# A change to a kernel

A Trainium2 kernel in Tile. Each change is traced through the code before it is run; then its result is given, and at the end why.

## The inputs

From the reference program:

~~~python
D_MODEL = 1024
BATCH = 1
SEQ = 512
DEPTH = 2
N_MEM = 256
EPS = 1e-6
HEAD_DIM = 128
RET_HEADS = D_MODEL // (2 * HEAD_DIM)
RET_DK = HEAD_DIM
RET_DV = HEAD_DIM
RET_CHUNK = 128
ROPE_BASE = 10000.0
HG_HEADS = D_MODEL // (2 * HEAD_DIM)
HG_DK = HEAD_DIM
HG_DV = HEAD_DIM
HG_CHUNK = 64
F_FLOOR = 1e-6
DSA_HEADS = D_MODEL // HEAD_DIM
DSA_HD = HEAD_DIM
DSA_BRANCHES = ((128, 1), (512, 4), (2048, 16))
DSA_BLOCK = 128
REL_BUCKETS = 32
REL_MAX_DIST = 2048
XA_HEADS = 4
XA_HD = D_MODEL // XA_HEADS
D_FF = ((8 * D_MODEL // 3 + 127) // 128) * 128
CONV_W = 3
N_EVEN = (DEPTH + 1) // 2
N_ODD = DEPTH // 2
EV_SIZES = (RET_HEADS * RET_DK, RET_HEADS * RET_DK, RET_HEADS * RET_DV, RET_HEADS * RET_DV,
            HG_HEADS * HG_DK, HG_HEADS * HG_DK, HG_HEADS * HG_DV, HG_HEADS * HG_DV)
EV_IN = sum(EV_SIZES)
EV_OUT = RET_HEADS * RET_DV + HG_HEADS * HG_DV
OD_IN = 3 * DSA_HEADS * DSA_HD
OD_OUT = DSA_HEADS * DSA_HD
_drawn_inputs = setup_inputs
def setup_inputs(seed: int = 0) -> dict:
    key = jax.random.key(seed)
    ks = iter(jax.random.split(key, 32))
    def nrm(shape, scale):
        return jax.random.normal(next(ks), shape, jnp.float32) * scale
    def gain(shape):
        return 1.0 + nrm(shape, 0.05)
    out_scale = 0.5
    return {
        'x': nrm((BATCH, SEQ, D_MODEL), 1.0),
        'mem': nrm((BATCH, N_MEM, D_MODEL), 1.0),
        'mix_norm_g': gain((DEPTH, D_MODEL)),
        'ev_w_in': nrm((N_EVEN, D_MODEL, EV_IN), D_MODEL ** -0.5),
        'ev_ret_norm_g': gain((N_EVEN, RET_HEADS, RET_DV)),
        'ev_hg_norm_g': gain((N_EVEN, HG_HEADS, HG_DV)),
        'hg_lb_logits': nrm((DEPTH + 1, HG_HEADS * HG_DK), 0.5),
        'ev_w_out': nrm((N_EVEN, EV_OUT, D_MODEL), out_scale * EV_OUT ** -0.5),
        'od_w_in': nrm((N_ODD, D_MODEL, OD_IN), D_MODEL ** -0.5),
        'od_q_norm_g': gain((N_ODD, DSA_HD)),
        'od_k_norm_g': gain((N_ODD, DSA_HD)),
        'rel_bias': nrm((REL_BUCKETS, DSA_HEADS), 0.5),
        'od_w_out': nrm((N_ODD, OD_OUT, D_MODEL), out_scale * OD_OUT ** -0.5),
        'xa_norm_g': gain((DEPTH, D_MODEL)),
        'xa_mem_norm_g': gain((DEPTH, D_MODEL)),
        'xa_w_q': nrm((DEPTH, D_MODEL, XA_HEADS * XA_HD), D_MODEL ** -0.5),
        'xa_w_kv': nrm((DEPTH, D_MODEL, 2 * XA_HEADS * XA_HD), D_MODEL ** -0.5),
        'xa_q_norm_g': gain((DEPTH, XA_HD)),
        'xa_k_norm_g': gain((DEPTH, XA_HD)),
        'xa_w_o': nrm((DEPTH, XA_HEADS * XA_HD, D_MODEL), out_scale * (XA_HEADS * XA_HD) ** -0.5),
        'ffn_norm_g': gain((DEPTH, D_MODEL)),
        'ffn_w_in': nrm((DEPTH, D_MODEL, 2 * D_FF), D_MODEL ** -0.5),
        'ffn_conv_w': nrm((DEPTH, CONV_W, D_FF), CONV_W ** -0.5),
        'ffn_conv_b': nrm((DEPTH, D_FF), 0.02),
        'ffn_w_out': nrm((DEPTH, D_FF, D_MODEL), out_scale * D_FF ** -0.5),
    }
def setup_inputs(seed=0):
    import zlib
    import numpy as np
    out = dict(_drawn_inputs(seed))
    spreads = {}
    factors = {'ev_ret_norm_g': 5.254,
     'ev_hg_norm_g': 4.963,
     'od_q_norm_g': 8.0,
     'od_k_norm_g': 8.0,
     'xa_norm_g': 8.0,
     'xa_mem_norm_g': 8.0,
     'xa_q_norm_g': 8.0,
     'xa_k_norm_g': 8.0,
     'ffn_conv_b': 6.724}
    for name, (base, spread) in spreads.items():
        noise = np.random.default_rng([zlib.crc32(name.encode()), seed]).standard_normal(out[name].shape)
        drawn = base * np.exp(spread * noise) if base else spread * noise
        out[name] = jnp.asarray(drawn.astype(out[name].dtype))
    for name, factor in factors.items():
        out[name] = (out[name] * factor).astype(out[name].dtype)
    return out
~~~

## The kernel

This version passes the check below. Parts that the changes do not touch are left out, as marked.

~~~python
import heapq
import math
from contextlib import ExitStack
import numpy as np
import concourse.bass as bass
import concourse.tile as tile
from concourse import mybir
from concourse.masks import make_identity
F32 = mybir.dt.float32
F32R = mybir.dt.float32r
U8 = mybir.dt.uint8
AF = mybir.ActivationFunctionType
ALU = mybir.AluOpType
AX = mybir.AxisListType
P = 128
D = 1024
KT = D // P
T = 512
TT = T // P
M = 256
MT = M // P
L = 2
H = 4
DH = 8
XH = 4
FF = 2816
FT = FF // P
EPS = 1e-6
FLOOR = 1e-6
NEG = -1e30
FHALF = FT // 2
WC = 1024
TABLES = {
# ... lines 34 to 39 left out
PCOLS = {}
# ... lines 41 to 48 left out
NPAR = _n
PE, ACT, DVE, POOL, SP = range(5)
CLASSES = {
# ... lines 52 to 68 left out
PARENT = {"x0": "a0", "k0": "a0", "k1": "a1"}
CLOSES = {"k0": ("x0",), "f0": ("k0", "a0"), "a1": ("f0",), "k1": ("f0",), "f1": ("k1", "a1")}
POOLS = ("base", "psum", "dram", "a0", "x0", "k0", "f0", "a1", "k1", "f1")
LAT = {(a, b): 140.0 for a in range(5) for b in range(5)}
# ... lines 73 to 76 left out
    __slots__ = ("cls", "first", "left", "slot", "phys", "writes", "reads", "last", "rank")
    def __init__(self, cls):
        self.cls = cls
        self.first = self.slot = self.phys = None
        self.left = 0
        self.last = 0.0
        self.writes, self.reads = [], []
class View:
    __slots__ = ("val", "idx", "ops")
    def __init__(self, val, idx, ops=()):
        self.val, self.idx, self.ops = val, idx, ops
    def __getitem__(self, key):
        return View(self.val, self.idx[key], self.ops + ((0, key),))
    def split(self, **kw):
        names = list(kw)
        pat = f"p ({' '.join(names)}) -> p {' '.join(names)}"
        known = {n: v for n, v in kw.items() if v}
        shape = [self.idx.shape[0]] + [v or -1 for v in kw.values()]
        return View(self.val, self.idx.reshape(shape), self.ops + ((1, pat, known),))
    def unsqueeze(self, ax):
        return View(self.val, np.expand_dims(self.idx, ax), self.ops + ((2, ax),))
    def bc(self, *shape):
        return View(self.val, np.broadcast_to(self.idx, shape), self.ops + ((3, list(shape)),))
    @property
    def cols(self):
        return int(np.prod(self.idx.shape[1:]))
    @property
    def psum(self):
        return CLASSES[self.val.cls][0] == "psum"
    def mask(self):
        if self.psum or self.val.cls in ("dram", "tabd"):
            return 1
        m = np.zeros(CLASSES[self.val.cls][2], bool)
        m[self.idx[0].ravel()] = True
        return int.from_bytes(np.packbits(m).tobytes(), "big")
    def ap(self):
        a = self.val.phys
        for o in self.ops:
            if o[0] == 0:
                a = a[o[1]]
            elif o[0] == 1:
                a = a.rearrange(o[1], **o[2])
            elif o[0] == 2:
                a = a.unsqueeze(o[1])
            else:
                a = a.broadcast_to(o[1])
        return a
class Op:
    __slots__ = ("i", "eng", "cost", "emit", "vals", "deps", "ndep", "ready", "dma", "pools", "start")
def ap(v):
    return v.ap() if isinstance(v, View) else v
class Program:
    def __init__(self, nc):
        self.nc = nc
        self.ops = []
        self.vals = {c: [] for c in CLASSES}
        self.table, self.table_load, self.table_users = None, None, []
    def new(self, cls, cols=None):
        v = Val(cls)
        self.vals[cls].append(v)
        w = CLASSES[cls][2]
        view = View(v, np.broadcast_to(np.arange(w, dtype=np.int32), (P, w)))
        return view if cols in (None, w) else view[:, :cols]
    def op(self, eng, cost, emit, reads, writes, dma=0, extra=()):
        o = Op()
        o.i, o.eng, o.cost, o.emit, o.dma = len(self.ops), eng, cost, emit, dma
        deps = set(extra)
        o.vals = []
        rd = [(v.val, v.mask()) for v in reads if isinstance(v, View)]
        wr = [(v.val, v.mask()) for v in writes if isinstance(v, View)]
        for val, m in rd + wr:
            deps.update(j for j, mj in val.writes if mj & m)
            if val not in o.vals:
                o.vals.append(val)
                val.left += 1
                if val.first is None:
                    val.first = o.i
        for val, m in wr:
            deps.update(j for j, mj in val.reads if mj & m)
        for val, m in wr:
            val.writes = [e for e in val.writes if e[1] & ~m] + [(o.i, m)]
            val.reads = [e for e in val.reads if e[1] & ~m]
        for val, m in rd:
            val.reads.append((o.i, m))
        deps.discard(o.i)
        o.deps = deps
        o.pools = {CLASSES[v.cls][0] for v in o.vals}
        self.ops.append(o)
        return o
    def mm(self, out, lhs, rhs, start=True, stop=True):
        n = out.cols
        if CLASSES[lhs.val.cls][3] == F32:
            cost = max(n / 0.6, 200.0) + 4
        else:
            cost = max(n / 2.4 + 3, 105.0)
        e = self.nc.tensor
        self.op(PE, cost, lambda: e.matmul(ap(out), ap(lhs), ap(rhs), start=start, stop=stop), [lhs, rhs], [out])
    def mm3(self, out, lhs, rhs, start, stop):
        self.mm(out, lhs[0], rhs[0], start, False)
        self.mm(out, lhs[0], rhs[1], False, False)
        self.mm(out, lhs[1], rhs[0], False, stop)
    def transpose(self, out, in_, ident):
        e = self.nc.tensor
        self.op(PE, 107, lambda: e.transpose(ap(out), ap(in_), ap(ident)), [in_, ident], [out])
    def act(self, out, in_, func, scale=None, bias=None, accum=None):
        ptr = any(isinstance(z, View) for z in (scale, bias, accum))
        cost = 0.833 * in_.cols + (52 if in_.psum else 95) + 93 * ptr
        e = self.nc.scalar
        name = TABLES.get(func)
        extra = ()
        if name is not None:
            if name != self.table:
                ld = self.op(ACT, 1283, lambda: e.preload_act_table_set(name), [], [], extra=self.table_users)
                self.table, self.table_load, self.table_users = name, ld.i, []
            extra = (self.table_load,)
        kw = {k: v for k, v in (("scale", scale), ("bias", bias), ("accum_out", accum)) if v is not None}
        o = self.op(ACT, cost,
                    lambda: e.activation(ap(out), ap(in_), func, **{k: ap(v) for k, v in kw.items()}),
                    [in_, scale, bias], [out, accum], extra=extra)
        if name is not None:
            self.table_users.append(o.i)
    def copy(self, out, in_, scale=None):
        self.act(out, in_, AF.Copy, scale=scale)
    def tt(self, out, a, b, op, eng=DVE):
        e = self.nc.vector if eng == DVE else self.nc.gpsimd
        cost = 1.042 * out.cols + 68 if eng == DVE else 2.39 * out.cols + 5
        self.op(eng, cost, lambda: e.tensor_tensor(ap(out), ap(a), ap(b), op=op), [a, b], [out])
    def ts(self, out, a, s1, s2, op0, op1=None, eng=DVE):
        e = self.nc.vector if eng == DVE else self.nc.gpsimd
        ptr = isinstance(s1, View) or isinstance(s2, View)
        cost = (1.042 if a.psum else 0.76 if ptr else 0.52) * out.cols + 68 if eng == DVE else 1.15 * out.cols + 10
        kw = {} if op1 is None else {"op1": op1}
        self.op(eng, cost, lambda: e.tensor_scalar(ap(out), ap(a), ap(s1), ap(s2), op0=op0, **kw),
                [a, s1, s2], [out])
    def stt(self, out, a, s, b, op0, op1):
        e = self.nc.vector
        self.op(DVE, 1.042 * out.cols + 130,
                lambda: e.scalar_tensor_tensor(ap(out), ap(a), ap(s), ap(b), op0=op0, op1=op1), [a, s, b], [out])
    def add_max(self, out, a, b, accum):
        e = self.nc.vector
        self.op(DVE, 1.042 * out.cols + 68,
                lambda: e.tensor_tensor_reduce(ap(out), ap(a), ap(b), 1.0, -3e38, ALU.add, ALU.max, ap(accum)),
                [a, b], [out, accum])
    def reduce(self, out, in_, op):
        e = self.nc.vector
        self.op(DVE, 1.042 * in_.cols + 68, lambda: e.tensor_reduce(ap(out), ap(in_), axis=AX.X, op=op),
                [in_], [out])
    def recip(self, out, in_):
        e = self.nc.vector
        self.op(DVE, 6.4 * out.cols + 60, lambda: e.reciprocal(ap(out), ap(in_)), [in_], [out])
    def scan(self, out, a, b):
        e = self.nc.vector
        self.op(DVE, 1.042 * out.cols + 68,
                lambda: e.tensor_tensor_scan(ap(out), ap(a), ap(b), 0.0, op0=ALU.mult, op1=ALU.add), [a, b], [out])
    def cpred(self, out, mask, data):
        e = self.nc.vector
        self.op(DVE, 1.042 * out.cols + 68, lambda: e.copy_predicated(ap(out), ap(mask), ap(data)),
                [out, mask, data], [out])
    def vcopy(self, out, in_):
        e = self.nc.vector
        self.op(DVE, 0.52 * out.cols + 68, lambda: e.tensor_copy(ap(out), ap(in_)), [in_], [out])
    def memset(self, out, c, eng=POOL):
        e = self.nc.vector if eng == DVE else self.nc.gpsimd
        self.op(eng, 0.6 * out.cols + 60, lambda: e.memset(ap(out), c), [], [out])
    def load(self, out, src, parts=P):
        e = self.nc.sync
        self.op(SP, 60, lambda: e.dma_start(ap(out), src), [], [out], dma=parts * out.cols * 4)
    def store(self, dst, in_):
        e = self.nc.sync
        self.op(SP, 60, lambda: e.dma_start(dst, ap(in_)), [in_], [], dma=P * in_.cols * 4)
    def schedule(self):
        ops = self.ops
        users = [[] for _ in ops]
        for o in ops:
            o.ndep, o.ready = len(o.deps), 0.0
            for d in o.deps:
                users[d].append(o)
        head = {c: 0 for c in CLASSES}
        for vs in self.vals.values():
            for k, v in enumerate(sorted((v for v in vs if v.first is not None), key=lambda v: v.first)):
                v.rank = k
        free = {c: [(0.0, k) for k in range(CLASSES[c][1])] for c in CLASSES}
        pool_left = {p: sum(p in o.pools for o in ops) for p in POOLS}
        waiting = [[] for _ in range(5)]
        avail = [[] for _ in range(5)]
        for o in ops:
            if not o.ndep:
                heapq.heappush(waiting[o.eng], (0.0, o.i))
        busy = [0.0] * 5
        dma_busy = t = 0.0
        order = []
        def placeable(o):
            fresh = {}
            for v in o.vals:
                if v.slot is None:
                    fresh.setdefault(v.cls, []).append(v.rank)
            for c, ranks in fresh.items():
                if max(ranks) >= head[c] + len(ranks) or sum(f[0] <= t for f in free[c]) < len(ranks):
                    return False
            return not any(pool_left[q] for p in o.pools for q in CLOSES.get(p, ()))
        while len(order) < len(ops):
            moved = False
            for e in range(5):
                if busy[e] > t:
                    continue
                while waiting[e] and waiting[e][0][0] <= t:
                    heapq.heappush(avail[e], heapq.heappop(waiting[e])[1])
                held, o = [], None
                while avail[e] and len(held) < 80:
                    i = heapq.heappop(avail[e])
                    if placeable(ops[i]):
                        o = ops[i]
                        break
                    held.append(i)
                for i in held:
                    heapq.heappush(avail[e], i)
                if o is None:
                    continue
                moved = True
                order.append(o)
                o.start = t
                busy[e] = end = t + o.cost
                if o.dma:
                    end = dma_busy = max(dma_busy, t + 1300) + o.dma / 330.0
                    end += 500
                for v in o.vals:
                    if v.slot is None:
                        place = min(f for f in free[v.cls] if f[0] <= t)
                        free[v.cls].remove(place)
                        v.slot = place[1]
                        head[v.cls] += 1
                    v.last = max(v.last, end)
                    v.left -= 1
                    if not v.left:
                        free[v.cls].append((v.last + 150, v.slot))
                for p in o.pools:
                    pool_left[p] -= 1
                for u in users[o.i]:
                    u.ready = max(u.ready, end + LAT[e, u.eng])
                    u.ndep -= 1
                    if not u.ndep:
                        heapq.heappush(waiting[u.eng], (u.ready, u.i))
            if not moved:
                later = [b for b in busy if b > t] + [w[0][0] for w in waiting if w and w[0][0] > t]
                later += [f[0] for fl in free.values() for f in fl if f[0] > t]
                if not later:
# ... lines 323 to 326 left out
    def emit(self, tc):
        spaces = {"psum": bass.MemoryType.PSUM, "dram": bass.MemoryType.DRAM}
        opened, tiles = [], {}
        def enter(p):
# ... lines 331 to 338 left out
            pool = es.enter_context(tc.tile_pool(name=p, bufs=1, **kw))
            for c, (q, n, w, dt) in CLASSES.items():
                if q == p:
                    rows = 1 if p == "dram" else P
                    for k in range(n):
                        tiles[c, k] = pool.tile([rows, w], dt, name=f"{c}_{k}", tag=f"{c}_{k}")
# ... lines 345 to 356 left out
class Trunk:
    def __init__(self, pr, a):
        self.pr, self.a = pr, a
# ... lines 360 to 374 left out
        self.acc = None
        self.wq = {}
    def col(self, name, i):
        c = PCOLS[name] + i
        return self.par[:, c : c + 1]
    def s(self, cols=None):
        return self.pr.new(self.sc, cols)
    def u(self, cols=None):
        return self.pr.new(f"u{self.l}", cols)
    def tiny(self, cols):
        return self.pr.new("tiny", cols)
    def at(self, cols=None):
        return self.pr.new("at", cols)
    def weights(self, name, i, cols=2 * WC):
        pr = self.pr
        his, los = [], []
        for c in range(0, cols, WC):
            n = min(WC, cols - c)
            raw, hi, lo = pr.new("raw", n), pr.new("whi", n), pr.new("wlo", n)
            pr.load(raw, self.a[name][i][:, c : c + n])
            for q in range(0, n, T):
                e = min(q + T, n)
                pr.copy(hi[:, q:e], raw[:, q:e])
                pr.tt(lo[:, q:e], raw[:, q:e], hi[:, q:e], ALU.subtract)
            his.append(hi)
            los.append(lo)
        return his, los
    def wpair(self, w, c, n):
        q, c = divmod(c, WC)
        return w[0][q][:, c : c + n], w[1][q][:, c : c + n]
    def pair(self, cols=None, cls=None):
        cls = cls or f"r{self.l}"
        return self.pr.new(cls, cols), self.pr.new(cls, cols)
    def split(self, src, hl):
        self.pr.copy(hl[0], src)
        self.pr.tt(hl[1], src, hl[0], ALU.subtract)
        return hl
    def rsqrt(self, ps, out=None):
        pr = self.pr
        n = ps.cols
        lg, y = self.s(n), self.s(n)
        pr.act(lg, ps, AF.Ln, bias=self.eps)
        pr.act(y, lg, AF.Exp, scale=-0.5)
        pr.act(lg, y, AF.Square)
        pr.stt(lg, ps, EPS, lg, ALU.add, ALU.mult)
        pr.ts(lg, lg, -0.5, 1.5, ALU.mult, ALU.add)
        out = y if out is None else out
        pr.tt(out, y, lg, ALU.mult)
        return out
    def rstd_cols(self, acc, nt):
        pr = self.pr
        ps = self.at(4)
        for t in range(nt):
            pr.mm(ps[:, t : t + 1], acc[:, t * P : (t + 1) * P], self.one[:, 0:1])
        ps = ps[:, :nt]
        lg, y = self.tiny(nt), self.tiny(nt)
        pr.act(lg, ps, AF.Ln, bias=self.eps)
        pr.act(y, lg, AF.Exp, scale=-0.5)
        pr.tt(lg, y, y, ALU.mult)
        pr.stt(lg, ps, EPS, lg, ALU.add, ALU.mult)
        pr.ts(lg, lg, -0.5, 1.5, ALU.mult, ALU.add)
        out = self.pr.new("keep", nt)
        pr.tt(out, y, lg, ALU.mult)
        return out
    def square_sum(self, k):
        pr = self.pr
        if k == 0:
            self.acc = pr.new("acc")
            pr.act(self.acc, self.x[k], AF.Square)
            return
        sq = pr.new("gs")
        pr.act(sq, self.x[k], AF.Square)
        pr.tt(self.acc, self.acc, sq, ALU.add, POOL if k < KT - 1 else DVE)
    def split_x(self, k, gname, layer):
        g = self.col(gname, layer * KT + k)
        hi, lo = self.pair(cls="ar")
        self.pr.copy(hi, self.x[k], scale=g)
        self.pr.stt(lo, self.x[k], g, hi, ALU.mult, ALU.subtract)
        return hi, lo
    def rstd(self, cls, need_cols=False, hcls=None):
        ps = self.mean(1024, self.split(self.acc, self.pair(cls=hcls)))
        r = self.rsqrt(ps, self.pr.new(cls))
        return r, self.rstd_cols(self.acc, TT) if need_cols else None
    def squares(self, u, hl):
        sq = self.s(u.cols)
        self.pr.act(sq, u, AF.Square)
        return self.split(sq, hl)
    def mean(self, n, hl):
        ps = self.at(hl[0].cols)
        self.pr.mm(ps, self.ones[n], hl[0], True, False)
        self.pr.mm(ps, self.ones[n], hl[1], False, True)
        return ps
    def proj(self, w, act, m, n=T):
        o = self.pr.new("pj", n)
        for k in range(KT):
            self.pr.mm3(o, self.wpair(w, k * 256 + m * P, P), act[k], k == 0, k == KT - 1)
        return o
    def proj_tok(self, w, act, t):
        o = self.pr.new("pj", 256)
        ts = slice(t * P, (t + 1) * P)
        for k in range(KT):
            hi, lo = act[k]
            self.pr.mm3(o, (hi[:, ts], lo[:, ts]), self.wpair(w, k * 256, 256), k == 0, k == KT - 1)
        return o
    def residual(self, m, ps):
        self.pr.tt(self.x[m], self.x[m], ps, ALU.add)
        self.square_sum(m)
    def out_proj(self, wname, y, order=range(KT)):
        act = {}
        ws = [self.weights(wname, 0), self.weights(wname, 1)]
        pss = [self.pr.new("pj") for _ in range(4)]
        for i, k in enumerate(order):
            act[k] = self.split(y[k], self.pair(cls="ar"))
            for m in range(4):
                self.pr.mm3(pss[m], self.wpair(ws[m // 2], k * 256 + (m % 2) * P, P), act[k], i == 0, i == KT - 1)
        for m in range(4):
            self.residual(m, pss[m])
        for c in range(2, 4):
            w = self.weights(wname, c)
            for m in range(2):
                self.residual(c * 2 + m, self.proj(w, act, m))
    def even_mixer(self):
        pr = self.pr
        w = None
        act = []
        for k in range(KT):
            pr.load(self.x[k], self.a["xT"][k])
            if k == 0:
                w = self.weights("ev_in", 0)
            act.append(self.split_x(k, "mix", 0))
            self.square_sum(k)
        r, rc = self.rstd("u0", True)
        ci = 0
        def chunk():
            nonlocal ci
            ci += 1
            return w if ci == 1 else self.weights("ev_in", ci - 1)
        dec = pr.new("dec")
        cosr, sinr, rmask = (pr.new("cs") for _ in range(3))
        masks = pr.new("mk").split(g=4, t=P)
        mraw = self.s()
        gates = [pr.new("o0") for _ in range(8)]
        rv = [pr.new("rv") for _ in range(TT)]
        gi = [pr.new("gi") for _ in range(TT)]
        fs = [pr.new("fs") for _ in range(H)]
        lb, oml = pr.new("keep", H), pr.new("keep", H)
        c0 = PCOLS["lbl"]
        lg = [self.par[:, c0 + i * H : c0 + (i + 1) * H] for i in range(3)]
        mx, e0, e1, e2 = (self.tiny(H) for _ in range(4))
        pr.tt(mx, lg[0], lg[1], ALU.max)
        pr.tt(mx, mx, lg[2], ALU.max)
        for e, g in ((e0, lg[0]), (e1, lg[1]), (e2, lg[2])):
            pr.tt(e, g, mx, ALU.subtract)
            pr.act(e, e, AF.Exp)
        pr.tt(e1, e1, e2, ALU.add)
        pr.tt(e1, e1, e0, ALU.add)
        pr.recip(e2, e1)
        pr.tt(lb, e0, e2, ALU.mult)
        pr.ts(oml, lb, -1.0, 1.0, ALU.mult, ALU.add)
        for c in range(2):
            w = chunk()
            for m in range(2):
                f = fs[c * 2 + m]
# ... lines 538 to 541 left out
        pr.load(mraw, self.a["hmask"])
        pr.vcopy(masks, mraw.split(g=4, t=P))
        def gate_chunks(base):
            for c in range(2):
                w = chunk()
                for m in range(2):
                    pr.tt(gates[base + c * 2 + m], self.proj(w, act, m), r, ALU.mult)
            for g in gates[base : base + 4]:
                pr.act(g, g, AF.Silu)
        gate_chunks(4)
        for c in range(2):
            w = chunk()
            for t in range(TT):
                pr.copy(gi[t][:, c * 256 : (c + 1) * 256], self.proj_tok(w, act, t), scale=rc[:, t : t + 1])
        for c in range(2):
            w = chunk()
            for m in range(2):
                q = self.u()
                pr.tt(q, self.proj(w, act, m), r, ALU.mult)
                h = c * 2 + m
                self.hgrn_head(h, q, fs[h], gi, gates[4 + h], lb, oml, rmask, masks)
        gate_chunks(0)
        def rv_chunk(c):
            w = chunk()
            for t in range(TT):
                ps = self.proj_tok(w, act, t)
                mu = self.tiny(2)
                pr.reduce(mu, ps.split(h=2, d=P), ALU.add)
                pr.ts(mu, mu, -1.0 / P, None, ALU.mult)
                for h in range(2):
                    pr.ts(rv[t][:, c * 256 + h * P : c * 256 + (h + 1) * P], ps[:, h * P : (h + 1) * P],
                          mu[:, h : h + 1], rc[:, t : t + 1], ALU.add, ALU.mult)
        pr.load(dec, self.a["decay"])
        pr.load(cosr, self.a["cos"])
        pr.load(sinr, self.a["sin"])
        pr.tt(cosr, cosr, r, ALU.mult)
        pr.tt(sinr, sinr, r, ALU.mult)
        dec = dec.split(h=H, t=T)
        rv_chunk(0)
        heads = []
        for h in range(H):
            w = chunk()
            q = self.rope(self.proj(w, act, 0), cosr, sinr)
            k = self.rope(self.proj(w, act, 1), cosr, sinr)
            heads.append(self.ret_head(h, q, k, rv, dec, gates[h]))
            next(heads[h])
            if h == H - 1:
                rv_chunk(1)
            if h < H - 2:
                next(heads[h], None)
        for g in heads:
            next(g, None)
        self.out_proj("ev_out", gates, [4, 5, 6, 7, 0, 1, 2, 3])
    def rope(self, ps, cosr, sinr):
        pr = self.pr
        half = P // 2
        sw, t1 = self.s(), self.s()
        pr.copy(sw[:half], ps[half:])
        pr.copy(sw[half:], ps[:half])
        pr.tt(t1, ps, cosr, ALU.mult)
        pr.tt(sw, sw, sinr, ALU.mult, POOL)
        pr.tt(t1, t1, sw, ALU.add)
        return self.split(t1, self.pair())
    def head_out(self, o, g, gate):
        pr = self.pr
        hl = self.squares(o, self.pair())
        pr.tt(gate, gate, o, ALU.mult)
        r = self.rsqrt(self.mean(128, hl))
        pr.stt(gate, gate, g, r, ALU.mult, ALU.mult)
    def ret_head(self, h, q, k, rv, dec, gate):
        pr = self.pr
        sts = []
        for j in range(TT):
            n = T - j * P
            ps = self.at(n)
            js = slice(j * P, (j + 1) * P)
            pr.mm3(ps, (k[0][:, js], k[1][:, js]), (q[0][:, j * P :], q[1][:, j * P :]), True, True)
            st = self.s(n)
            pr.tt(st, ps, dec[:, h, :n], ALU.mult)
            sts.append(st)
        yield
        o = self.at()
        for j in range(TT):
            pr.mm(o[:, j * P :], rv[j][:, h * P : (h + 1) * P], sts[j], j == 0, j == TT - 1)
        self.head_out(o, self.col("retg", h), gate)
    def hgrn_head(self, h, q, f, gi, gate, lb, oml, rmask, masks):
        pr = self.pr
        pr.ts(f, f, oml[:, h : h + 1], lb[:, h : h + 1], ALU.mult, ALU.add)
        lf, cum, pd = self.s(), self.s(), self.s()
        pr.ts(lf, f, FLOOR, None, ALU.max, eng=POOL)
# ... lines 632 to 637 left out
        def grams(lhs, rhs, gi_):
            ps = self.at()
            for j in range(TT):
                js = slice(j * P, (j + 1) * P)
                pr.mm(ps[:, js], lhs[:, js], rhs[:, js])
            pr.cpred(pd3, masks[:, gi_ : gi_ + 1, :].bc(P, TT, P), ps.split(j=TT, t=P))
        e, xk = self.s(), self.s()
        c3 = cum.split(b=None, s=8)
        pr.tt(e.split(b=None, s=8), c3, c3[:, :, 3:4].bc(P, T // 8, 8), ALU.subtract)
        pr.act(xk, e, AF.Exp, scale=-1.0)
# ... lines 648 to 665 left out
        pr.tt(ks.split(c=None, s=64), last.bc(P, 8, 64), cc, ALU.subtract)
# ... lines 667 to 678 left out
        pr.tt(m2[:, 0:8:7], m2[:, 1:7:5], el[:, 1:7:5], ALU.mult)
        def mul(out, src, m, lo, hi):
            o3, s3 = (t.split(c=None, s=64)[:, lo:hi] for t in (out, src))
            pr.tt(o3, s3, m[:, lo:hi].unsqueeze(2).bc(P, hi - lo, 64), ALU.mult)
# ... lines 683 to 694 left out
        s1, s2 = self.s(256), self.s()
# ... lines 696 to 712 left out
    def rel_table(self):
        pr, nc = self.pr, self.pr.nc
# ... lines 715 to 726 left out
        def store():
            nc.sync.dma_start(flat.val.phys.rearrange("o (h u) -> (o h) u", u=640), ap(tab[:DH]))
        pr.op(SP, 60, store, [tab], [flat], dma=DH * 2560)
        def spread(h, dst):
            def emit():
                src = flat.val.phys[0]
                nc.sync.dma_start(dst.val.phys.rearrange("o (p u) -> (o p) u", u=640),
                                  bass.AP(src.tensor, src.offset + h * 640, [[0, P], [1, 640]]))
            pr.op(SP, 60, emit, [flat], [dst], dma=P * 2560)
        for h in range(DH):
            spread(h, self.reld[h])
    def rel_load(self, h, tb):
        pr, nc = self.pr, self.pr.nc
        def emit():
            src = self.reld[h].val.phys[0]
            nc.sync.dma_start(ap(tb), bass.AP(src.tensor, src.offset + P - 1, [[639, P], [1, T]]))
        pr.op(SP, 60, emit, [self.reld[h]], [tb], dma=P * T * 4)
    def odd_mixer(self, act):
        pr = self.pr
        vp = [[pr.new("kv1") for _ in range(4)] for _ in range(TT)]
        vp = [((v[0], v[1]), (v[2], v[3])) for v in vp]
        ot = [pr.new("o1") for _ in range(DH)]
        qg = pr.new("keep", 1)
        pr.ts(qg, self.col("odq", 0), P ** -0.5, None, ALU.mult)
        r, rc = self.rstd("u1", True)
        def v_chunk(c):
            w = self.weights("od_in", c)
            for t in range(TT):
                ps = self.proj_tok(w, act, t)
                cs = slice(c % 2 * 256, (c % 2 + 1) * 256)
                hi, lo = (v[c // 2][:, cs] for v in vp[t])
                pr.copy(hi, ps, scale=rc[:, t : t + 1])
                pr.stt(lo, ps, rc[:, t : t + 1], hi, ALU.mult, ALU.subtract)
        heads = []
        for h in range(DH):
            w = self.weights("od_in", 4 + h)
            qk = []
            for m, g in enumerate((qg, self.col("odk", 0))):
                u = self.u()
                pr.tt(u, self.proj(w, act, m), r, ALU.mult)
                qk.append((u, self.squares(u, self.pair()), g))
            heads.append(self.dsa_head(h, qk, vp, ot[h]))
            next(heads[h])
            if h % 2 == 0:
                v_chunk(h // 2)
            if h:
                next(heads[h - 1], None)
        next(heads[DH - 1], None)
        self.out_proj("od_out", ot)
    def dsa_head(self, h, qk, vp, ot):
        pr = self.pr
        tb = self.s()
        self.rel_load(h, tb)
        prs = []
        for u, sq, g in qk:
            rn = self.rsqrt(self.mean(128, sq))
            pr.stt(u, u, g, rn, ALU.mult, ALU.mult)
            prs.append(self.split(u, self.pair()))
        q, k = prs
        pa, pb, pc = self.s(), self.s(), self.s()
        pt = [pa[:, 0:P], pb[:, 0 : 2 * P], pa[:, P:], pc]
        for i in range(TT):
            n = (i + 1) * P
            ps = self.at(n)
            qs = slice(i * P, (i + 1) * P)
            pr.mm3(ps, (q[0][:, qs], q[1][:, qs]), (k[0][:, :n], k[1][:, :n]), True, True)
            p = pt[i]
            mx, den = self.tiny(1), self.tiny(1)
            pr.add_max(p, ps, tb[:, (3 - i) * P :], mx)
            pr.ts(mx, mx, -1.0, None, ALU.mult)
            pr.act(p, p, AF.Exp, bias=mx, accum=den)
            pr.recip(den, den)
            pr.ts(p, p, den, None, ALU.mult)
        yield
        parts = []
        for js in ((0,), (1, 3), (2,)):
            n = sum(T - j * P for j in js)
            tp = self.at(n)
            c = 0
            for j in js:
                for i in range(j, TT):
                    pr.transpose(tp[:, c : c + P], pt[i][:, j * P : (j + 1) * P], self.ident)
                    c += P
            hi, lo = self.split(tp, self.pair(n))
            c = 0
            for j in js:
                e = c + T - j * P
                parts.append((j, (hi[:, c:e], lo[:, c:e])))
                c = e
        o = self.at()
        hs = slice(h % 4 * P, (h % 4 + 1) * P)
        for i, (j, pp) in enumerate(parts):
            hi, lo = (v[h // 4][:, hs] for v in vp[j])
            pr.mm3(o[:, j * P :], (hi, lo), pp, i == 0, i == len(parts) - 1)
        pr.copy(ot, o)
    def cross(self, l):
        pr = self.pr
# ... lines 824 to 826 left out
        mact = []
        for k2 in range(KT // 2):
# ... lines 829 to 831 left out
            for u in range(2):
                k = k2 * 2 + u
                g = self.col("xam", l * KT + k)
                us = slice(u * M, (u + 1) * M)
                pr.copy(hi2[:, us], raw[:, us], scale=g)
                pr.stt(lo2[:, us], raw[:, us], g, hi2[:, us], ALU.mult, ALU.subtract)
                mact.append((hi2[:, us], lo2[:, us]))
                if k == 0:
                    pr.act(macc, raw[:, us], AF.Square)
                else:
                    sq = self.s(M)
                    pr.act(sq, raw[:, us], AF.Square)
                    pr.tt(macc, macc, sq, ALU.add, POOL)
        rm = self.rsqrt(self.mean(1024, self.split(macc, self.pair(M))), self.s(M))
        rmc = self.rstd_cols(macc, MT)
        kp = []
        vp = [[self.pair(cls=kvc) for _ in range(2)] for _ in range(MT)]
        def v_chunk(c):
            w = self.weights(f"xa_kv{l}", 4 + c)
            for t in range(MT):
                pv = self.proj_tok(w, mact, t)
                hi, lo = (v[:, c % 2 * 256 : (c % 2 + 1) * 256] for v in vp[t][c // 2])
                pr.copy(hi, pv, scale=rmc[:, t : t + 1])
                pr.stt(lo, pv, rmc[:, t : t + 1], hi, ALU.mult, ALU.subtract)
        for h in range(XH):
            w = self.weights(f"xa_kv{l}", h)
            evac = self.qk_evac(w, mact, rm, M)
            v_chunk(h)
            us = self.qk_norm(evac, "xak", l)
            khi, klo = self.pair(cls=kvc)
            for m in range(2):
                ms = slice(m * M, (m + 1) * M)
                kp.append(self.split(us[m], (khi[:, ms], klo[:, ms])))
        r, _ = self.rstd(f"u{l}")
        act = [self.split_x(k, "xa", l) for k in range(KT)]
        for h in range(XH):
            qu = self.qk_evac(self.weights(f"xa_q{l}", h), act, r, T)
            self.xa_head(h, qu, kp, vp, ot, l)
        self.out_proj(f"xa_o{l}", ot)
    def qk_evac(self, w, act, r, n):
        pr = self.pr
        us = []
        for m in range(2):
            if n == M:
                u = self.u()
                u, sq = u[:, :M], u[:, M:]
            else:
                u, sq = self.u(), self.s()
            pr.tt(u, self.proj(w, act, m, n), r, ALU.mult)
            pr.act(sq, u, AF.Square)
            us.append((u, sq))
        return us
    def qk_norm(self, us, gname, l):
        pr = self.pr
        (u0, s0), (u1, s1) = us
        pr.tt(s0, s0, s1, ALU.add, POOL)
        rn = self.rsqrt(self.mean(256, self.split(s0, self.pair(s0.cols))))
        for m, u in enumerate((u0, u1)):
            pr.stt(u, u, self.col(gname, l * 2 + m), rn, ALU.mult, ALU.mult)
        return u0, u1
    def xa_head(self, h, qu, kp, vp, ot, l):
        pr = self.pr
        sc = 1.0 / 16.0
# ... lines 895 to 930 left out
        pr = self.pr
        act = [self.split_x(k, "ffn", l) for k in range(KT)]
        r, _ = self.rstd(f"t{l}", hcls=f"hid{l}")
# ... lines 934 to 962 left out
    def run(self, stop=99):
        act = None
        for l in range(L):
# ... lines 966 to 980 left out
            if stop == 3 * l + 3:
                return
def _tiles(w, cols):
    k = w.shape[0]
    w = w[:, cols] if cols is not None else w
    return np.ascontiguousarray(w.reshape(k // P, P, -1).transpose(1, 0, 2)).reshape(P, -1)
def _chunks(w, starts):
    return np.stack([
        _tiles(w, np.concatenate([np.arange(s, s + P) for s in st])) for st in starts
    ])
def _t5_bucket(dist):
    exact = 16
    d = np.maximum(dist, 0)
    lr = (np.log(np.maximum(d, 1).astype(np.float32) / np.float32(exact)) / np.float32(math.log(2048 / exact)))
    large = np.minimum(exact + (lr.astype(np.float32) * np.float32(16)).astype(np.int32), 31)
    return np.where(d < exact, d, large)
def _shape_consts():
    c = {}
    half = P // 2
    inv = 1.0 / (10000.0 ** (np.arange(half, dtype=np.float64) / half))
    ang = (np.arange(T, dtype=np.float32)[None, :] * inv.astype(np.float32)[:, None]).astype(np.float64)
    c["cos"] = np.concatenate([np.cos(ang), np.cos(ang)], 0).astype(np.float32)
    c["sin"] = np.concatenate([-np.sin(ang), np.sin(ang)], 0).astype(np.float32)
    diff = np.arange(T)[None, :] - np.arange(P)[:, None]
    dec = np.zeros((P, H, T))
    for h in range(H):
        lgm = math.log(1.0 - 2.0 ** (-5 - h))
        dec[:, h] = np.where(diff >= 0, np.exp(lgm * np.maximum(diff, 0)), 0.0) * P ** -0.5
    c["decay"] = dec.astype(np.float32)
    c["rmask"] = np.broadcast_to((np.arange(T) % 64 != 0).astype(np.float32), (P, T)).copy()
    s = np.arange(P)[:, None]
    t = np.arange(P)[None, :]
# ... lines 1013 to 1017 left out
    mult = (dist <= 128).astype(int) + (dist % 4 == 0) + (dist % 16 == 0)
    ok = (dist >= 0) & (mult > 0)
    oh = np.zeros((33, 640), np.float32)
    oh[_t5_bucket(dist), np.arange(640)] = 1.0
    oh[32] = np.where(ok, np.log(np.maximum(mult, 1)), NEG)
    c["onehot"] = oh
    return c
def _layout(inputs):
    f = {k: np.asarray(v) for k, v in inputs.items()}
    a = {}
    a["xT"] = np.ascontiguousarray(f["x"][0].T).reshape(KT, P, T)
    a["memT"] = np.ascontiguousarray(
        f["mem"][0].T.reshape(KT // 2, 2, P, M).transpose(0, 2, 1, 3)).reshape(KT // 2, P, 2 * M)
    vecs = {
        "mix": f["mix_norm_g"], "xa": f["xa_norm_g"], "xam": f["xa_mem_norm_g"], "ffn": f["ffn_norm_g"],
        "retg": f["ev_ret_norm_g"], "hgg": f["ev_hg_norm_g"], "lbl": f["hg_lb_logits"],
        "odq": f["od_q_norm_g"], "odk": f["od_k_norm_g"], "xaq": f["xa_q_norm_g"], "xak": f["xa_k_norm_g"],
        "cw": f["ffn_conv_w"], "cb": f["ffn_conv_b"],
    }
    a["par"] = np.ascontiguousarray(np.concatenate([vecs[n].reshape(-1, P) for n in PCOLS], 0).T)
    rq, rk, rv, rg, gq, gf, gi, gg = (512 * i for i in range(8))
    st = []
    for b in (gf, gg, gi, gq, rg):
        st += [(b, b + P), (b + 2 * P, b + 3 * P)]
    st.append((rv, rv + P))
    st += [(rq + h * P, rk + h * P) for h in range(H)]
    st.append((rv + 2 * P, rv + 3 * P))
    a["ev_in"] = _chunks(f["ev_w_in"][0], st)
    seq = [(i * 256, i * 256 + P) for i in range(4)]
    a["ev_out"] = _chunks(f["ev_w_out"][0], seq)
    st = [(2 * D + s0, 2 * D + s1) for s0, s1 in seq] + [(h * P, D + h * P) for h in range(DH)]
    a["od_in"] = _chunks(f["od_w_in"][0], st)
    a["od_out"] = _chunks(f["od_w_out"][0], seq)
    a["rel_bias"] = np.ascontiguousarray(f["rel_bias"])
    for l in range(L):
        a[f"xa_q{l}"] = _chunks(f["xa_w_q"][l], seq)
        a[f"xa_kv{l}"] = _chunks(f["xa_w_kv"][l], seq + [(D + s0, D + s1) for s0, s1 in seq])
        a[f"xa_o{l}"] = _chunks(f["xa_w_o"][l], seq)
        a[f"ff_in{l}"] = _chunks(f["ffn_w_in"][l], [(i * P, FF + i * P) for i in range(FT)])
        wo = f["ffn_w_out"][l]
        a[f"ff_out{l}"] = np.stack([
            _tiles(wo[hf * FHALF * P : (hf + 1) * FHALF * P], np.arange(m * P, (m + 1) * P))
            for m in range(KT) for hf in range(2)])
    a.update(_shape_consts())
    return {k: np.ascontiguousarray(v) for k, v in a.items()}
def kernel(**inputs):
    import concourse.bacc as _bacc
    from concourse.bass_utils import run_bass_kernel_spmd as _run
    arrays = _layout(inputs)
    nc = _bacc.Bacc("TRN2", target_bir_lowering=False, num_devices=1)
    aps = {k: nc.dram_tensor(f"in_{k}", v.shape, mybir.dt.from_np(v.dtype), kind="ExternalInput").ap()
           for k, v in arrays.items()}
    aps["out"] = nc.dram_tensor("out_xT", (KT, P, T), F32, kind="ExternalOutput").ap()
# ... lines 1071 to 1078 left out
~~~

## The check

Each version is built for the chip and then run in the instruction-level simulator with its race detector on. The run must end, and the outputs must be finite and agree with the reference within bounds. A version can fail by a data race, a semaphore race, a deadlock, NaN or inf, wrong values, a read of memory that it has not written, or a refusal by the build. The simulator fills memory that was never written with NaN and refuses most reads of bytes that still belong to an earlier tile. Tile gives a tile its slot at its first write; tiles of one tag take their slots in the order in which the code first writes them, while other ready work may be reordered; a deadlock over slots is found when the kernel is built. The race detector takes semaphore waits and drains, with what follows from them, as order. Queue order serves between TensorE's matmuls and transposes, except in the row-tile case below; on another engine it does not order a compute instruction's write after an earlier compute instruction's read, whatever the distance. It also counts as data races, when nothing orders them, two engines on one PSUM bank and 32-partition quadrant, reads included; two matmuls from different row tiles of one tiling mode into one bank and quadrant; and two Pool instructions in which different Q7 cores both read or both write the same 16 partitions, the cores being counted from each operand's start partition. A wait on an engine's compute instruction covers its earlier compute instructions. Most reads of SBUF or PSUM bytes last written under another tensor's name are refused, padding included.

## Change 1, to the kernel above

~~~diff
--- before.py
+++ after.py
@@ -122,7 +122,7 @@
                 a = a.broadcast_to(o[1])
         return a
 class Op:
-    __slots__ = ("i", "eng", "cost", "emit", "vals", "deps", "ndep", "ready", "dma", "pools", "start")
+    __slots__ = ("i", "eng", "cost", "emit", "vals", "deps", "ndep", "ready", "dma", "pools", "start", "port")
 def ap(v):
     return v.ap() if isinstance(v, View) else v
 class Program:
@@ -140,6 +140,7 @@
     def op(self, eng, cost, emit, reads, writes, dma=0, extra=()):
         o = Op()
         o.i, o.eng, o.cost, o.emit, o.dma = len(self.ops), eng, cost, emit, dma
+        o.port = eng in (DVE, POOL) and self.shares_port(eng, reads, writes)
         deps = set(extra)
         o.vals = []
         rd = [(v.val, v.mask()) for v in reads if isinstance(v, View)]
@@ -163,12 +164,18 @@
         o.pools = {CLASSES[v.cls][0] for v in o.vals}
         self.ops.append(o)
         return o
+    @staticmethod
+    def shares_port(eng, reads, writes):
+        wide = [v for v in reads if isinstance(v, View) and v.cols > 8]
+        if any(v.psum for v in wide) or not wide:
+            return False
+        return eng == POOL or len(wide) > 1 or all(v.cols > 8 for v in writes)
     def mm(self, out, lhs, rhs, start=True, stop=True):
         n = out.cols
         if CLASSES[lhs.val.cls][3] == F32:
-            cost = max(n / 0.6, 200.0) + 4
+            cost = max(n / 0.6, 200.0) + 24
         else:
-            cost = max(n / 2.4 + 3, 105.0)
+            cost = max(n / 2.4 + 13, 108.0)
         e = self.nc.tensor
         self.op(PE, cost, lambda: e.matmul(ap(out), ap(lhs), ap(rhs), start=start, stop=stop), [lhs, rhs], [out])
     def mm3(self, out, lhs, rhs, start, stop):
@@ -263,7 +270,7 @@
             if not o.ndep:
                 heapq.heappush(waiting[o.eng], (0.0, o.i))
         busy = [0.0] * 5
-        dma_busy = t = 0.0
+        dma_busy = port_busy = t = 0.0
         order = []
         def placeable(o):
             fresh = {}
@@ -295,7 +302,10 @@
                 moved = True
                 order.append(o)
                 o.start = t
-                busy[e] = end = t + o.cost
+                begin = max(t, port_busy) if o.port else t
+                busy[e] = end = begin + o.cost
+                if o.port:
+                    port_busy = end
                 if o.dma:
                     end = dma_busy = max(dma_busy, t + 1300) + o.dma / 330.0
                     end += 500
@@ -444,7 +454,7 @@
             return
         sq = pr.new("gs")
         pr.act(sq, self.x[k], AF.Square)
-        pr.tt(self.acc, self.acc, sq, ALU.add, POOL if k < KT - 1 else DVE)
+        pr.tt(self.acc, self.acc, sq, ALU.add, DVE if k == KT - 1 or self.l < 0 else POOL)
     def split_x(self, k, gname, layer):
         g = self.col(gname, layer * KT + k)
         hi, lo = self.pair(cls="ar")
@@ -469,13 +479,18 @@
         for k in range(KT):
             self.pr.mm3(o, self.wpair(w, k * 256 + m * P, P), act[k], k == 0, k == KT - 1)
         return o
-    def proj_tok(self, w, act, t):
-        o = self.pr.new("pj", 256)
-        ts = slice(t * P, (t + 1) * P)
-        for k in range(KT):
-            hi, lo = act[k]
-            self.pr.mm3(o, (hi[:, ts], lo[:, ts]), self.wpair(w, k * 256, 256), k == 0, k == KT - 1)
-        return o
+    def proj_tok(self, name, i, act, nt):
+        pss = [self.pr.new("pj") for _ in range(nt)]
+        for half in range(2):
+            w = self.weights(name, i + half)
+            for k in range(KT // 2):
+                kk = half * (KT // 2) + k
+                hi, lo = act[kk]
+                rhs = self.wpair(w, k * 512, 512)
+                for t in range(nt):
+                    ts = slice(t * P, (t + 1) * P)
+                    self.pr.mm3(pss[t], (hi[:, ts], lo[:, ts]), rhs, kk == 0, kk == KT - 1)
+        return pss
     def residual(self, m, ps):
         self.pr.tt(self.x[m], self.x[m], ps, ALU.add)
         self.square_sum(m)
@@ -509,6 +524,10 @@
             nonlocal ci
             ci += 1
             return w if ci == 1 else self.weights("ev_in", ci - 1)
+        def tok_chunk():
+            nonlocal ci
+            ci += 2
+            return self.proj_tok("ev_in", ci - 2, act, TT)
         dec = pr.new("dec")
         cosr, sinr, rmask = (pr.new("cs") for _ in range(3))
         masks = pr.new("mk").split(g=4, t=P)
@@ -549,10 +568,8 @@
             for g in gates[base : base + 4]:
                 pr.act(g, g, AF.Silu)
         gate_chunks(4)
-        for c in range(2):
-            w = chunk()
-            for t in range(TT):
-                pr.copy(gi[t][:, c * 256 : (c + 1) * 256], self.proj_tok(w, act, t), scale=rc[:, t : t + 1])
+        for t, ps in enumerate(tok_chunk()):
+            pr.copy(gi[t], ps, scale=rc[:, t : t + 1])
         for c in range(2):
             w = chunk()
             for m in range(2):
@@ -561,23 +578,21 @@
                 h = c * 2 + m
                 self.hgrn_head(h, q, fs[h], gi, gates[4 + h], lb, oml, rmask, masks)
         gate_chunks(0)
-        def rv_chunk(c):
-            w = chunk()
-            for t in range(TT):
-                ps = self.proj_tok(w, act, t)
-                mu = self.tiny(2)
-                pr.reduce(mu, ps.split(h=2, d=P), ALU.add)
+        def rv_chunk():
+            for t, ps in enumerate(tok_chunk()):
+                mu = self.tiny(H)
+                pr.reduce(mu, ps.split(h=H, d=P), ALU.add)
                 pr.ts(mu, mu, -1.0 / P, None, ALU.mult)
-                for h in range(2):
-                    pr.ts(rv[t][:, c * 256 + h * P : c * 256 + (h + 1) * P], ps[:, h * P : (h + 1) * P],
-                          mu[:, h : h + 1], rc[:, t : t + 1], ALU.add, ALU.mult)
+                for h in range(H):
+                    hs = slice(h * P, (h + 1) * P)
+                    pr.ts(rv[t][:, hs], ps[:, hs], mu[:, h : h + 1], rc[:, t : t + 1], ALU.add, ALU.mult)
         pr.load(dec, self.a["decay"])
         pr.load(cosr, self.a["cos"])
         pr.load(sinr, self.a["sin"])
         pr.tt(cosr, cosr, r, ALU.mult)
         pr.tt(sinr, sinr, r, ALU.mult)
         dec = dec.split(h=H, t=T)
-        rv_chunk(0)
+        rv_chunk()
         heads = []
         for h in range(H):
             w = chunk()
@@ -585,8 +600,6 @@
             k = self.rope(self.proj(w, act, 1), cosr, sinr)
             heads.append(self.ret_head(h, q, k, rv, dec, gates[h]))
             next(heads[h])
-            if h == H - 1:
-                rv_chunk(1)
             if h < H - 2:
                 next(heads[h], None)
         for g in heads:
@@ -750,11 +763,8 @@
         pr.ts(qg, self.col("odq", 0), P ** -0.5, None, ALU.mult)
         r, rc = self.rstd("u1", True)
         def v_chunk(c):
-            w = self.weights("od_in", c)
-            for t in range(TT):
-                ps = self.proj_tok(w, act, t)
-                cs = slice(c % 2 * 256, (c % 2 + 1) * 256)
-                hi, lo = (v[c // 2][:, cs] for v in vp[t])
+            for t, ps in enumerate(self.proj_tok("od_in", c * 2, act, TT)):
+                hi, lo = vp[t][c]
                 pr.copy(hi, ps, scale=rc[:, t : t + 1])
                 pr.stt(lo, ps, rc[:, t : t + 1], hi, ALU.mult, ALU.subtract)
         heads = []
@@ -767,8 +777,8 @@
                 qk.append((u, self.squares(u, self.pair()), g))
             heads.append(self.dsa_head(h, qk, vp, ot[h]))
             next(heads[h])
-            if h % 2 == 0:
-                v_chunk(h // 2)
+            if h % 4 == 0:
+                v_chunk(h // 4)
             if h:
                 next(heads[h - 1], None)
         next(heads[DH - 1], None)
@@ -847,16 +857,15 @@
         kp = []
         vp = [[self.pair(cls=kvc) for _ in range(2)] for _ in range(MT)]
         def v_chunk(c):
-            w = self.weights(f"xa_kv{l}", 4 + c)
-            for t in range(MT):
-                pv = self.proj_tok(w, mact, t)
-                hi, lo = (v[:, c % 2 * 256 : (c % 2 + 1) * 256] for v in vp[t][c // 2])
+            for t, pv in enumerate(self.proj_tok(f"xa_kv{l}", 4 + c * 2, mact, MT)):
+                hi, lo = vp[t][c]
                 pr.copy(hi, pv, scale=rmc[:, t : t + 1])
                 pr.stt(lo, pv, rmc[:, t : t + 1], hi, ALU.mult, ALU.subtract)
         for h in range(XH):
             w = self.weights(f"xa_kv{l}", h)
             evac = self.qk_evac(w, mact, rm, M)
-            v_chunk(h)
+            if h % 2 == 0:
+                v_chunk(h // 2)
             us = self.qk_norm(evac, "xak", l)
             khi, klo = self.pair(cls=kvc)
             for m in range(2):
@@ -988,6 +997,9 @@
     return np.stack([
         _tiles(w, np.concatenate([np.arange(s, s + P) for s in st])) for st in starts
     ])
+def _wide(w, starts):
+    k = w.shape[0] // 2
+    return np.stack([_tiles(w[hf * k : (hf + 1) * k], np.arange(s, s + 512)) for s in starts for hf in range(2)])
 def _t5_bucket(dist):
     exact = 16
     d = np.maximum(dist, 0)
@@ -1036,22 +1048,23 @@
     }
     a["par"] = np.ascontiguousarray(np.concatenate([vecs[n].reshape(-1, P) for n in PCOLS], 0).T)
     rq, rk, rv, rg, gq, gf, gi, gg = (512 * i for i in range(8))
-    st = []
-    for b in (gf, gg, gi, gq, rg):
-        st += [(b, b + P), (b + 2 * P, b + 3 * P)]
-    st.append((rv, rv + P))
-    st += [(rq + h * P, rk + h * P) for h in range(H)]
-    st.append((rv + 2 * P, rv + 3 * P))
-    a["ev_in"] = _chunks(f["ev_w_in"][0], st)
+    w = f["ev_w_in"][0]
+    def feat(*bases):
+        return _chunks(w, [(b + c * 2 * P, b + (c * 2 + 1) * P) for b in bases for c in range(2)])
+    a["ev_in"] = np.concatenate([
+        feat(gf, gg), _wide(w, [gi]), feat(gq, rg), _wide(w, [rv]),
+        _chunks(w, [(rq + h * P, rk + h * P) for h in range(H)])])
     seq = [(i * 256, i * 256 + P) for i in range(4)]
     a["ev_out"] = _chunks(f["ev_w_out"][0], seq)
-    st = [(2 * D + s0, 2 * D + s1) for s0, s1 in seq] + [(h * P, D + h * P) for h in range(DH)]
-    a["od_in"] = _chunks(f["od_w_in"][0], st)
+    w = f["od_w_in"][0]
+    a["od_in"] = np.concatenate([
+        _wide(w, [2 * D, 2 * D + 512]), _chunks(w, [(h * P, D + h * P) for h in range(DH)])])
     a["od_out"] = _chunks(f["od_w_out"][0], seq)
     a["rel_bias"] = np.ascontiguousarray(f["rel_bias"])
     for l in range(L):
         a[f"xa_q{l}"] = _chunks(f["xa_w_q"][l], seq)
-        a[f"xa_kv{l}"] = _chunks(f["xa_w_kv"][l], seq + [(D + s0, D + s1) for s0, s1 in seq])
+        w = f["xa_w_kv"][l]
+        a[f"xa_kv{l}"] = np.concatenate([_chunks(w, seq), _wide(w, [D, D + 512])])
         a[f"xa_o{l}"] = _chunks(f["xa_w_o"][l], seq)
         a[f"ff_in{l}"] = _chunks(f["ffn_w_in"][l], [(i * P, FF + i * P) for i in range(FT)])
         wo = f["ffn_w_out"][l]
~~~

### Trace

1. Hunks in order.
- `Op.__slots__` gains "port". `op` sets `o.port`, `shares_port` is new, and the `mm` costs change. No buffer is touched.
- `schedule` gains `port_busy`, which alters `busy` and `end`.
- `square_sum` picks the engine by `self.l < 0`.
- `proj_tok` now opens `nt` PSUM "pj" tiles, 512 wide, over two weight chunks ("raw", "whi", "wlo").
- `tok_chunk`, `gi`, `rv_chunk` and both `v_chunk`s use it. `mu` is 4 wide in "tiny".
- `_wide` and `_layout` repack `ev_in`, `od_in` and `xa_kv`.

2. Port code. Could `v.cols` meet a None in `writes`? Only `act` passes `[out, accum]` with a possible None. It runs on ACT, and `eng in (DVE, POOL) and ...` stops before the call. DVE and POOL helpers pass Views: `tt`, `ts`, `stt`, `add_max` (accum is a View), `reduce`, `recip`, `scan`, `cpred`, `vcopy`. Float scalars in `reads` are filtered by `isinstance`. `memset` has no reads, so `not wide` returns False. Custom `pr.op` calls in the left-out part of rel_table are not visible; the visible ones there are on SP.

3. Scheduler order. Could a later `end` break the emitted order? `order.append(o)` still happens once per op. A user enters `waiting` only when `u.ndep` reaches 0, after every producer was appended. Slots return to `free` only at `not v.left`, after the last toucher was appended. Thus the order stays topological for any cost values. `begin >= t` keeps `busy[e]` a finite future time, and `later` picks it up. `o.start = t` does not reflect the port wait; no printed line reads it.

4. `self.l < 0`. Does `self.l` exist when `square_sum` first runs? `__init__` and `run` are partly left out. In `even_mixer`, the loop calling `square_sum` runs straight into `rstd("u0", True)`, whose `self.pair(cls=None)` forms `f"r{self.l}"`. No printed line between them assigns `l`, so it was already set. If `l` is 0 or 1, the choice equals the old one: POOL for k = 1..6, DVE for k = 7. If it were negative, DVE adds two SBUF tensors, which is legal.

5. Layout of a wide chunk. `_wide`: w has 1024 rows, so `k = 512`. `_tiles(w[0:512], 512 columns)` reshapes to (4, 128, 512), transposes to (128, 4, 512) and ends as [128, 2048]. `_chunks` gives 8 x 256 = 2048, so `np.concatenate` along dim 0 fits. Chunk order is s0h0, s0h1, s1h0, s1h1.

6. `proj_tok` by hand.
- half 0, k = 0: `wpair(w, 0, 512)` gives q = 0, columns 0:512, against `act[0]`.
- k = 1: 512:1024 of q = 0. k = 2: `divmod(1024, 1024)` gives q = 1, 0:512. k = 3: q = 1, 512:1024.
- half 1, k = 3: kk = 7, again q = 1, 512:1024.

No slice crosses a 1024-column tile. Weight row (half*4 + k)*128 + p matches feature tile kk. `start` is true only at kk = 0 in the first matmul of `mm3`; `stop` falls on kk = 7. Each t has its own tile.

7. Matmul legality. The output is [128, 512] fp32 = 2048 bytes, one bank. The Trainium skill's PSUM page limits a matmul output to one bank and says `first_mm` clears the written bits of its whole bank. Do the four interleaved groups clear each other? `out_proj` already holds four full "pj" tiles open, and a PSUM tile is padded to a bank, so each group has its own bank. The stationary operand is 128 x 128, and the moving one 512 columns as in `proj`.

8. Chunk indices. `ev_in`: gf 0-1, gg 2-3, gi 4-5, gq 6-7, rg 8-9, rv 10-11, heads 12-15: 16 in all. After gf and `gate_chunks(4)`, ci = 4; `tok_chunk` makes it 6 and passes 4. gq takes 6, 7; rg takes 8, 9; ci = 10. rv makes it 12 and passes 10. Heads use 12..15. `feat` reproduces (b, b+P), (b+2P, b+3P). Its closure over `w` is called before `w` is rebound to `od_w_in`.

`od_in`: V at 0-3, `c * 2` gives 0 and 2, heads at `4 + h`. `xa_kv`: K 0-3, V at `4 + c * 2` = 4 and 6, ending at index 7. All in range.

9. Values in place.
- `gi[t]` gets columns gi..gi+511; the old code filled it in two 256 halves, total 512.
- `rv`: reduce over [128, 4, 128] gives `mu` [128, 4]; `tiny(H)` already occurs, so width 4 exists. Each head uses its own mean column and `rc`.
- Odd V: `vp[t][c]` is (hi, lo), column h % 4 * 128 of half h // 4, matching 2D + c*512.
- Cross V: head h lay at half h // 2, column h % 2 * 256; unchanged.

The exact widths of "gi", "kv1" and the cross V class are in left-out CLASSES lines. The old slices reach exactly 512 in each.

10. Are V halves written before use? Odd: h = 0 writes half 0; at h = 1 head 0's second part reads it. At h = 4 half 1 is written, then head 3 reads half 0. At h = 5 head 4 reads half 1; the final head 7 reads half 1. Cross: halves are written at h = 0 and 2, before any `xa_head`. Retention: `rv_chunk()` completes all of `rv` before the first `ret_head`. Recorded `deps` follow.

11. Slot deadlock. The oldest unscheduled op has the lowest unplaced rank in its classes, and every earlier op is done, so it blocks over slots only if program-order live counts exceed the slots. In `proj_tok` four "pj" are live (two in cross). Earlier `proj` tiles are already consumed: `qk_evac` and the `tt` by `r` precede `v_chunk`. `out_proj` already needs four at once. Weights: half 0's pair is dead before half 1's begins in program order, while `out_proj` holds two whole `weights` results. "tiny" needs one `mu` at a time. This does not deadlock.

12. Cross-engine access. Evacuation by ACT or DVE reads pj only after the `kk == 7` matmul, through deps on the same tile. In cross and odd, `pr.copy` on ACT and `pr.stt` on DVE both read one bank, but `stt` needs `hi` from the copy, so they are ordered. In `gi` only ACT reads; in `rv` only DVE does. GpSimd touches no PSUM here.

13. Weighing. Old callers of `proj_tok` in left-out lines cannot be seen; every printed caller is converted. No fault was found. The riskiest new access is four accumulations staying open across a weight reload; `pss = [self.pr.new("pj") for _ in range(4)]` in `out_proj` shows the slots, and the `kk == 7` stop closes the sums. The forecast is a pass.

Verdict before the run: it passes the check (chance of passing: 90 in 100).

### Result

The version read memory that it had not written, or went out of bounds.

~~~text
RuntimeError: Attempt to read data for sbuf tensor kv1_8_6160 (id: 242) accessed memory that's potentially conflicting with
  - g0_0_3493 (line 354, 
~~~

## Trying a fix

The message, cut after `line 354, `, refuses a read of `kv1_8`: its bytes still carry the name `g0_0`, so no write of `kv1_8` came first. In `odd_mixer`, `vp[t]` is `((v[0], v[1]), (v[2], v[3]))`: a pair of hi halves, then a pair of lo halves. The old `v[c // 2]` over `vp[t]` and the reader `v[h // 4]` in `dsa_head` follow that order. The changed `hi, lo = vp[t][c]` does not; step 9 misreads it. Chunk 0 fills `v[0]` and `v[1]` of four tiles, likely slots 0 to 7. Head 0 then reads the unwritten `v[2]`, likely slot 8. The repair can write `v[c]` and `v[2 + c]`; mending the writer leaves the reader alone. In `cross`, `vp[t][c]` really is one hi/lo pair.

~~~diff
--- before.py
+++ after.py
@@ -765,5 +765,5 @@
         def v_chunk(c):
             for t, ps in enumerate(self.proj_tok("od_in", c * 2, act, TT)):
-                hi, lo = vp[t][c]
+                hi, lo = (v[c] for v in vp[t])
                 pr.copy(hi, ps, scale=rc[:, t : t + 1])
                 pr.stt(lo, ps, rc[:, t : t + 1], hi, ALU.mult, ALU.subtract)
~~~

Chunk 0 now writes `v[0]` and `v[2]`, exactly what heads 0 to 3 read; chunk 1, at h = 4, writes `v[1]` and `v[3]` before head 4 reads them. The reads gain recorded dependencies on those writes. Sixteen "kv1" values are still used, first touched in the old kernel's order, so slots should suffice. What remains is a later fault that the early stop hid, such as wrong values in the wide chunks; the layout arithmetic speaks against it. Chance of passing: 91 in 100.

The patched version passed the check.

The run confirms that with hi and lo indexed as `dsa_head` reads them, the whole change passes, wide chunks and slots included; the patched version was not run on a chip. The patch cures the fault: it adds no order beyond the missing dependencies and gives up no part of the change. The port model and the new costs were not tested alone. No other printed place needs mending.

## Why change 1 failed

The rule comes from the code: writer and reader must index one nested structure the same way. In `odd_mixer` the first index into `vp[t]` is hi or lo and the second one the half. Before the change `(v[c // 2][:, cs] for v in vp[t])` kept that order.

A chip would be harmed (not run): heads 0 to 2 would add stale bytes as lo. Head 3 would take the other half's hi as lo, and heads 4 to 7 would take `v[1]`, the first half's lo, as hi.

The trace in hindsight. Step 9 went wrong: "Odd V: `vp[t][c]` is (hi, lo)". It gave the odd mixer's `vp` the nesting of the cross one.

The line `vp = [((v[0], v[1]), (v[2], v[3])) for v in vp]`, set beside the unchanged reader in `dsa_head` and the deleted writer line, would have shown this before the run.

Step 10 inherited the mistake. "h = 0 writes half 0" is false, since it writes both hi tiles and no lo tile, so "head 0's second part reads it" holds for hi only. "At h = 4 half 1 is written" is false too: that call writes `v[2]` and `v[3]`, both lo tiles. Its "Recorded `deps` follow" fails for head 0's read of `v[2]`: no earlier write exists to depend on, and the later write merely waits for the read. Step 13's "No fault was found" fell with them. The patched version makes these statements of steps 9 and 10 true in substance, with `(v[c] for v in vp[t])` as the pair.

To carry over. When a change rewrites how a nested list of tiles is built, written or read, name the tile each index picks at construction, writer and reader, separately for each function, even where two functions use the same variable name and the same new line.
